# A change to a kernel

A Trainium2 kernel in raw Bass for eight cores. Each change is traced through the code before it is run; then its result is given, and at the end why.

## The inputs

From the reference program:

~~~python
D_MODEL = 1024
BATCH = 1
SEQ = 1024
DEPTH = 1
CTX_LEN = 256
GRID_W = 64
MLA_HEADS = 16
QK_NOPE = 64
QK_ROPE = 32
V_DIM = 64
Q_LORA = 256
KV_LORA = 128
ROPE_PAIRS = QK_ROPE // 4
ROPE_BASE = 10000.0
Q_BLOCK = 128
ATTN_SCALE = (QK_NOPE + QK_ROPE) ** -0.5
D_INNER = 2 * D_MODEL
SSM_HEAD_DIM = 64
SSM_HEADS = D_INNER // SSM_HEAD_DIM
SSM_GROUPS = 8
D_STATE = 128
D_CONV = 5
CHUNK = 128
CONV_DIM = D_INNER + 2 * SSM_GROUPS * D_STATE
D_FF = 4 * D_MODEL
N_MOD = 6
EPS = 1e-6
IN_SPLITS = (Q_LORA, KV_LORA, QK_ROPE, D_INNER, CONV_DIM, 2 * SSM_HEADS, D_MODEL, D_MODEL)
D_IN_PROJ = Q_LORA + KV_LORA + QK_ROPE + D_INNER + CONV_DIM + 2 * SSM_HEADS + 2 * D_MODEL
kernel_name = "hybrid_mla_ssd_dit_block"
~~~

The reference program's inputs, by name, type and shape, before any split over the cores:

~~~text
x: float32 [1, 1024, 1024]
c: float32 [1, 1024]
ctx: float32 [1, 256, 1024]
c_ctx: float32 [1024]
norm1_g: float32 [1, 1024]
norm2_g: float32 [1, 1024]
w_mod: float32 [1, 1024, 6144]
b_mod: float32 [1, 6144]
w_in: float32 [1, 1024, 8672]
q_a_g: float32 [1, 256]
w_uq: float32 [1, 256, 1536]
kv_a_g: float32 [1, 128]
w_ukv: float32 [1, 128, 2048]
qk_q_g: float32 [1, 96]
qk_k_g: float32 [1, 96]
conv_w: float32 [1, 5, 4096]
conv_b: float32 [1, 4096]
dt_bias: float32 [1, 2, 32]
a_log: float32 [1, 2, 32]
d_skip: float32 [1, 2, 32]
ssm_norm_g: float32 [1, 2048]
w_proj_a: float32 [1, 1024, 1024]
w_proj_b: float32 [1, 2048, 1024]
w_out: float32 [1, 1024, 1024]
w_mlp1: float32 [1, 1024, 4096]
w_mlp2: float32 [1, 4096, 1024]
~~~

## The kernel

This version passes the check below. Parts that the changes do not touch are left out, as marked.

~~~python
from contextlib import ExitStack
import numpy as np
import concourse.bass as bass
from concourse import mybir
F32 = mybir.dt.float32
F32R = mybir.dt.float32r
ALU = mybir.AluOpType
ACT = mybir.ActivationFunctionType
AX_X = mybir.AxisListType.X
CORES = 8
P = 128
D = 1024
KD = D // P
NLAT, NCTX = 1024, 256
NTOK = NLAT + NCTX
LT, CT = NLAT // P, NCTX // P
NT = LT + CT
OWN = CT
# ... lines 19 to 21 left out
HEADS, NOPE, ROPE, VD = 16, 64, 32, 64
# ... lines 23 to 26 left out
SH, GROUPS, DS = 32, 8, 128
# ... lines 28 to 30 left out
TAPS = 5
PAD = TAPS // 2
TPAD = P + 2 * PAD
# ... lines 34 to 53 left out
        self.eng, self.sem, self.n = eng, sem, 0
# ... lines 55 to 65 left out
    def sem(self, name):
        return self.nc.alloc_semaphore(name=name)
def root(pool, step, out, squares, width, minus_half):
    step(pool.tensor_scalar(squares, squares, 1.0 / width, EPS, ALU.mult, ALU.add))
# ... lines 70 to 81 left out
def norm_in(k, block, keep, hH, hL, hown, load_more, raw, raw_in, first_hi, first_lo):
# ... lines 83 to 85 left out
    with ExitStack() as st:
        sb = lambda n, s, dt=F32: k.sb(st, n, s, dt)
        sem = lambda n: k.sem("n_" + n)
# ... lines 89 to 112 left out
        def _(sp):
            sp.dma_start(cT[:], io["cvec"]).then_inc(c_in, 16)
            n_wm = t = n_front = 0
            for kind in LOADS:
# ... lines 117 to 124 left out
                else:
                    if t >= X_RING:
                        sp.wait_ge(turned, KD // 2 * ((t - X_RING) // 2 + 1))
                    src = io["ctx"][t * P:(t + 1) * P] if t < CT else io["x"][(t - CT) * P:(t - CT + 1) * P]
# ... lines 129 to 188 left out
        def _(dve):
# ... lines 190 to 192 left out
            dve.tensor_reduce(sel[:], ident.rearrange("p (j s) -> p s j", j=P // QUAD)[:, 0:2], AX_X, ALU.add).then_inc(sel_ok, 1)
# ... lines 194 to 198 left out
            def scale(t):
# ... lines 200 to 202 left out
            scale(0)
            scale(1)
# ... lines 205 to 210 left out
            step_v(dve.tensor_tensor(modT[:], raw_mod, bcast(bT[:].unsqueeze(2), 2 * KD, 2), ALU.add))
            s = modT[:, KD:]
            step_v(dve.tensor_scalar(s, s, 1.0, None, ALU.add))
            dve.tensor_tensor(s, s, bcast(n1[:].unsqueeze(2), KD, 2), ALU.mult).then_inc(mod_ok, 1)
            n_.scale = scale
# ... lines 216 to 229 left out
        def evac_a(act, r):
# ... lines 231 to 234 left out
            for bank in (0, 2):
                act.wait_ge(turned, KD // 2 * r + bank + 1)
                for kt in (2 * bank, 2 * bank + 1):
                    ins = act.activation(hT[:, r % H_RING, kt], turned_part(kt), ACT.Identity, scale=modT[:, KD + kt, s:s + 1], bias=modT[:, kt, s:s + 1])
            ins.then_inc(ev_a, 1)
        def evac_v(dve, r):
# ... lines 241 to 244 left out
            for bank in (1, 3):
                dve.wait_ge(turned, KD // 2 * r + bank + 1)
                for kt in (2 * bank, 2 * bank + 1):
                    ins = dve.tensor_scalar(hT[:, r % H_RING, kt], turned_part(kt), modT[:, KD + kt, s:s + 1], modT[:, kt, s:s + 1], ALU.mult, ALU.add)
# ... lines 249 to 288 left out
def item_of(g, what):
    return SMALL_ITEMS + CQ_ITEMS + GROUP_ITEMS * g + ("xs0", "xs1", "B", "z0", "z1").index(what)
def slot_of(i):
    return min(i, 2) if i < SMALL_ITEMS + CQ_ITEMS + 1 else (i - 2) % FRONT_SPLIT
def before_in_slot(i):
    return i - 1 if i < SMALL_ITEMS + CQ_ITEMS + 1 else i - 5 if i < SMALL_ITEMS + CQ_ITEMS + 3 else i - FRONT_SPLIT
def job_of(g, ct, seg=0):
    return JOB_GROUP + JOBS_PER_GROUP * g + len(SEGS) * ct + seg
def turn_numbers():
    order = [("ckv", 0, j) for j in range(3)]
    for it in range(GROUPS):
        if it >= 1:
            order += [("B", it - 1, j) for j in range(3)]
        if it >= 2:
            order.append(("u", it - 2, 0))
        order += [("xs0", it, j) for j in range(3)] + [("xs1", it, j) for j in range(3)]
    order += [("B", GROUPS - 1, j) for j in range(3)] + [("u", GROUPS - 2, 0), ("u", GROUPS - 1, 0)]
    return {x: n for n, x in enumerate(order)}
TURN = turn_numbers()
def ssd_params(k, st):
    sb = lambda n, s: k.sb(st, n, s)
    return ([sb(n, [P, 2 * SH]) for n in ("bias", "nega")]
            + [sb("skip2", [P, 2, SH]), sb("conv", [P, GROUPS, 4, TAPS + 1]), sb("gains", [P, GROUPS, 2]), sb("gT", [P, 3]), sb("gr", [P, ROPE])])
def load_params(k, act, params, par_in):
    io = k.io
    bias, nega, skip2, conv, gains, gT, gr = params
    loads = [(dst, src.partition_broadcast(P)) for dst, src in (
        (bias[:], io["dt_bias"]), (nega[:], io["a_log"]), (skip2[:].rearrange("p d h -> p (d h)"), io["d_skip"]), (gr[:], io["k_rope_gain"]))]
    for dst, src in loads + [(conv[:], io["conv"]), (gains[:], io["ssm_gain"]), (gT[:], io["c_gain"])]:
        act.dma_start(dst, src).then_inc(par_in, 16)
def ssd(k, block, norm, params, par_in, keep, hH, hL, hown, cqT, ckvT, kr, uT, raw, raw_in, wH, wL, hi_ok, lo_ok):
    nc, io, last = k.nc, k.io, Handed()
    const, eps = keep["const"], keep["eps"]
    bias, nega, skip2, conv, gains, gT, gr = params
    ident = const[:, K_IDENT:K_IDENT + P]
    masks = const[:, K_MASKS:K_EDGE].rearrange("p (m n) -> p m n", m=4)
    edge = const[:, K_EDGE:K_SCAN].rearrange("p (s t x) -> p s t x", s=2, t=NT)
    scan = const[:, K_SCAN:K_ALL]
    N = NT * 2 * SH
    with ExitStack() as st:
        sb = lambda n, s, dt=F32: k.sb(st, n, s, dt)
        sem = lambda n: k.sem("s_" + n)
        xw = sb("xw", [P, XW_RING, 2 * GC])
        tk = sb("tk", [P, NT, GC + DS])
        wc = sb("wc", [P, KD, P])
        ones = sb("ones", [P, P])
        skip = sb("skip", [P, SH])
        W = sb("W", [P, NT, 2, SH])
        DT, EA = (sb(n, [P, 2, SH]) for n in ("DT", "EA"))
        DA = [sb(n, [P, 2, SH], F32R) for n in ("DAH", "DAL")]
        ends = sb("ends", [P, 2, P], F32R)
        pre = sb("pre", [P, NT, TPAD])
        cv = sb("cv", [P, 2, NTOK])
        preC = sb("preC", [P, TPAD])
        cvC = sb("cvC", [P, P])
        H = sb("H", [P, 2 * GC])
        EC = sb("EC", [P, R * P])
        both = sb("both", [P, 2, R * P])
        sr = [sb(n, [P, 2, R * P], F32R) for n in ("srH", "srL")]
        cbm = ones
        xo = sb("xo_s", [P, GC])
        t1 = sb("t1", [P, 2, GC])
        xd = sb("xd", [P, GC])
        zs = sb("zs", [P, 2, GC])
        u = sb("u", [P, GC])
        ss = sb("ss_s", [P, 3, 2 * NT + 1])
        ssu = sb("ss_u", [P, 3])
        ps = k.banks(st, "ps_ssd")
        v, m, e, l, u_t, dA = (tk[:].rearrange("p t n -> p (t n)")[:, j * N:(j + 1) * N] for j in range(6))
        cs = xw[:].rearrange("p s n -> p (s n)")[:, 0:NT * KV_W].rearrange("p (t n) -> p t n", t=NT)
        cq = xw[:].rearrange("p s n -> p (s n)")[:, NT * KV_W:NT * KV_W + QL]
        cvf = cv[:].rearrange("p a n -> p (a n)")
        ka, kb = (cvf[:, j * LT * ROPE:(j + 1) * LT * ROPE].rearrange("p (t x) -> p t x", t=LT) for j in range(2))
        rope = cvf[:, 2 * LT * ROPE:4 * LT * ROPE].rearrange("p (a t x) -> p a t x", a=2, t=LT)
        junk = t1[:, 0]
        wc_in, rope_in, cq_mm, cq_ev, first_used = sem("wc_in"), sem("rope_in"), sem("cq_mm"), sem("cq_ev"), sem("first_used")
        ring_mm, ring_ev, dt_ev = sem("ring_mm"), sem("ring_ev"), sem("dt_ev")
# ... lines 366 to 372 stand in the diff
        usq_ok, rs_ok, un_ok, z_mm, z_ev, pads = sem("usq_ok"), sem("rs_ok"), sem("un_ok"), sem("z_mm"), sem("z_ev"), sem("pads")
        chain_v, chain_a, chain_p = sem("chain_v"), sem("chain_a"), sem("chain_p")
        h = (hH, hL)
        w = (wH, wL)
        def piece(i, k_rows):
            return [t[:, slot_of(i)].rearrange("p (k n) -> p k n", k=k_rows) for t in w]
        def wait_piece_used(eng, i):
            if i == 0:
                eng.wait_ge(first_used, 1)
            elif i < SMALL_ITEMS:
                eng.wait_ge(ring_mm, NT)
            elif i < SMALL_ITEMS + CQ_ITEMS:
                eng.wait_ge(cq_mm, i - SMALL_ITEMS + 1)
            else:
                g, j = divmod(i - SMALL_ITEMS - CQ_ITEMS, GROUP_ITEMS)
                if j < 3:
                    eng.wait_ge(ring_mm, job_of(g, j, len(SEGS) - 1) + 1)
                else:
                    eng.wait_ge(z_mm, g + 1)
        def per_head(ap, n=R):
# ... lines 393 to 398 stand in the diff
        def _(sp):
            def load(i):
                sp.wait_ge(lo_ok, i - FRONT_RAW + 1)
                sp.dma_start(raw[:, i % FRONT_RAW], io["w_front"][i]).then_inc(raw_in[i % FRONT_RAW], 16)
            for g in range(GROUPS):
                for what in ("xs0", "xs1", "B"):
                    load(item_of(g, what))
                if g >= 1:
                    sp.wait_ge(ring_mm, job_of(g - 1, 3) + 1)
                else:
                    norm.wait_left(sp)
                sp.dma_start(wc[:].rearrange("p k n -> p (k n)"), io["w_c"][g]).then_inc(wc_in, 16)
                for what in ("z0", "z1"):
                    load(item_of(g, what))
        @block.tensor
        def _(pe):
            def ring(n):
                if n >= 3:
                    if n - 3 < NT:
                        pe.wait_ge(dt_ev, n - 2)
                    else:
                        pe.wait_ge(ring_ev, n - 3 - NT + 1)
                return ps[:, n % 3]
            def turn_bank(*job):
                n = TURN[job]
                if n >= 2:
                    pe.wait_ge(turn_ev, n - 1)
                return ps[:, 4 + n % 2]
            def small_part(t, a, b, halves=range(2)):
                for half, kk in ((half, kk) for half in halves for kk in range(KD // 2)):
                    k_all = half * KD // 2 + kk
                    ins = pe.matmul(ps[:, t % 3, 0:SMALL_W], h[a][:, k_all, t * P:(t + 1) * P], piece(half, KD // 2)[b][:, kk],
                                    start=k_all == 0 and (a, b) == SMALL_PARTS[0], stop=k_all == KD - 1 and (a, b) == SMALL_PARTS[-1])
                return ins
            def cq_own(half):
                if half == 0:
                    norm.wait_split(pe, OWN // 2)
                pe.wait_ge(lo_ok, SMALL_ITEMS + half + 1)
                wp = piece(SMALL_ITEMS + half, KD // 2)
                for kk in range(KD // 2):
                    k_all = half * KD // 2 + kk
                    for a, b in PARTS:
                        ins = pe.matmul(ps[:, 3, 0:QL], h[a][:, k_all, OWN * P:(OWN + 1) * P], wp[b][:, kk],
                                        start=k_all == 0 and (a, b) == PARTS[0], stop=k_all == KD - 1 and (a, b) == PARTS[-1])
                ins.then_inc(cq_mm, 1)
            def small():
                last = len(RANGES) - 1
                for r, (t0, t1) in enumerate(RANGES):
                    for t in (t0, t1 - 1):
                        norm.wait_rounded(pe, t)
                        ring(t)
                        if r < last or t == t0:
                            if t == 0:
                                pe.wait_ge(hi_ok, SMALL_ITEMS)
                            small_part(t, *SMALL_PARTS[0])
                            if t == 0:
                                pe.wait_ge(lo_ok, SMALL_ITEMS)
                            small_part(t, *SMALL_PARTS[1])
                        if t == (t1 - 1 if r == 0 else t0) and r < last:
                            norm.turn_pair(r + 1)
                    norm.wait_split(pe, r)
                    if r < last:
                        for t in (t0, t1 - 1):
                            small_part(t, *SMALL_PARTS[2]).then_inc(ring_mm, 1)
                        if r >= last - CQ_ITEMS:
                            cq_own(r - last + CQ_ITEMS)
                    else:
                        small_part(t0, *SMALL_PARTS[2]).then_inc(ring_mm, 1)
                        for halves in ((0,), (1,)):
                            for a, b in SMALL_PARTS:
                                ins = small_part(t1 - 1, a, b, halves)
                            ins.then_inc(first_used if halves == (0,) else ring_mm, 1)
            def stream(g, ct, segs=SEG_ALL):
                i = item_of(g, ("xs0", "xs1", "B")[ct])
                pe.wait_ge(lo_ok, i + 1)
                wp = piece(i, KD)
                for seg in segs:
                    tok, width = SEGS[seg]
                    o = ring(job_of(g, ct, seg))
# ... lines 478 to 504 left out
            def turn_compressed():
                pe.wait_ge(sc_ok, 1)
                for j in range(3):
# ... lines 508 to 512 left out
                    ins.then_inc(turn_mm, 1)
# ... lines 514 to 521 left out
            def turn_rows(g, ct, cuts=TURN_ALL):
                what = ("xs0", "xs1", "B")[ct]
                pe.wait_ge(xb_ok, 4 * g + ct + 1)
                row = cv[:, (3 * g + ct) % 2]
                for j in cuts:
# ... lines 527 to 530 left out
                    ins.then_inc(turn_mm, 1)
            def state(g, begin=0, end=len(STATE_TILES)):
                if g >= 1 and begin == 0:
                    pe.wait_ge(t1_ok, g)
                for n in range(begin, end):
                    t = STATE_TILES[n]
                    if n == 0 or t in (TURN_CUTS[1][0], TURN_CUTS[2][0]):
                        j = [a <= t < b for a, b in TURN_CUTS].index(True)
                        pe.wait_ge(turn_ev, TURN["B", g, j] + 1)
# ... lines 540 to 551 left out
            def own_states(g):
                pe.wait_ge(xb_ok, 4 * g + 4)
                if g >= 1:
                    pe.wait_ge(cbm_ok, g)
                pe.matmul(ps[:, 3, GC:GC + P], cv[:, (3 * g + 2) % 2, OWN * P:(OWN + 1) * P], cvC[:], start=True, stop=True).then_inc(cb_mm, 1)
# ... lines 557 to 559 left out
                ins.then_inc(yo_mm, 1)
            def own_y(g):
                pe.wait_ge(ec_ok, g + 1)
                pe.wait_ge(xo_ok, g + 1)
                for r in range(R):
                    ins = pe.matmul(ps[:, 7, r * P:(r + 1) * P], EC[:, r * P:(r + 1) * P], xo[:, r // 2 * P:(r // 2 + 1) * P], start=True, stop=True)
                ins.then_inc(y_mm, 1)
            def turn_u(g):
                pe.wait_ge(un_ok, g + 1)
                o = turn_bank("u", g, 0)
                for c in range(2):
                    ins = pe.transpose(o[:, c * P:(c + 1) * P], u[:, c * P:(c + 1) * P], ident)
                ins.then_inc(turn_mm, 1)
            small()
            for g in range(GROUPS):
                stream(g, 0, (0, 1))
                if g >= 1:
                    turn_rows(g - 1, 2, (0, 1))
                stream(g, 0, (2,))
                if g >= 1:
                    turn_rows(g - 1, 2, (2,))
                    state(g - 1, 0, STATE_FIRST)
                stream(g, 1, (0,))
                if g >= 1:
                    state(g - 1, STATE_FIRST)
                if g >= 2:
                    turn_u(g - 2)
                stream(g, 1, (1, 2))
                if g == 0:
                    turn_compressed()
                    decays()
                if g >= 1:
                    own_decays(g - 1)
                    own_states(g - 1)
                turn_rows(g, 0, (0, 1))
                stream(g, 2, (0,))
                turn_rows(g, 0, (2,))
                stream(g, 2, (1, 2))
                if g == GROUPS - 1:
                    z_own(g)
                c_own(g)
                if g >= 1:
                    own_y(g - 1)
                turn_rows(g, 1, (0, 1))
                if g < GROUPS - 1:
                    z_own(g)
                turn_rows(g, 1, (2,))
            last.turn_rows, last.state, last.own_decays, last.own_states, last.own_y, last.turn_u = turn_rows, state, own_decays, own_states, own_y, turn_u
        @block.scalar
        def _(act):
            step = Chain(act, chain_a)
            def hi(i):
                act.wait_ge(raw_in[i % FRONT_RAW], 16 * (i // FRONT_RAW + 1))
                if i >= FRONT_SPLIT:
                    wait_piece_used(act, before_in_slot(i))
                act.activation(wH[:, slot_of(i)], raw[:, i % FRONT_RAW], ACT.Copy).then_inc(hi_ok, 1)
            def rows_in(g, ct, segs=SEG_ALL):
                for seg in segs:
                    tok, width = SEGS[seg]
                    n = job_of(g, ct, seg)
                    act.wait_ge(ring_mm, n + 1)
                    if seg == 0 and (g or ct):
                        act.wait_ge(conv_ok, 4 * g + ct if ct else 4 * g - 1)
                    act.activation(pre[:, tok // P:(tok + width) // P, PAD:PAD + P],
                                   ps[:, n % 3, 0:width].rearrange("p (t n) -> p t n", n=P), ACT.Copy).then_inc(ring_ev, 1)
            def c_in(g):
                n = job_of(g, 3)
                act.wait_ge(ring_mm, n + 1)
                if g >= 1:
                    act.wait_ge(conv_ok, 4 * g)
                act.activation(preC[:], ps[:, n % 3, 0:TPAD], ACT.Copy).then_inc(ring_ev, 1)
            def state_out(g):
                act.wait_ge(st_mm, len(STATE_TILES) * (g + 1))
# ... lines 633 to 638 stand in the diff
                act.activation(row, row, ACT.Silu).then_inc(xb_ok, 1)
            def turned(*job):
                n = TURN[job]
                act.wait_ge(turn_mm, n + 1)
                return ps[:, 4 + n % 2]
            def rows_turned(g, ct, cuts=TURN_ALL):
                what = ("xs0", "xs1", "B")[ct]
                if g == 0 and ct == 0:
                    act.wait_ge(tab_ok, 1)
                if g >= 1 and ct == 0:
                    act.wait_ge(xd_ok, g)
                if g >= 1 and ct == 2:
                    act.wait_ge(st_mm, len(STATE_TILES) * g)
                for j in cuts:
                    t0, t1_ = TURN_CUTS[j]
                    o = turned(what, g, j)
                    act.activation(tk[:, t0:t1_, ct * P:(ct + 1) * P], o[:, 0:(t1_ - t0) * P].rearrange("p (t n) -> p t n", n=P),
                                   ACT.Copy).then_inc(turn_ev, 1)
            def compressed_squares(begin, end):
                act.wait_ge(dt_ev, NT)
                kinds = ((KVL, 0), (ROPE, KVL))
                for t in range(begin, end):
                    for j, (width, c0) in enumerate(kinds):
                        step(act.activation(junk[:, 0:width], cs[:, t, c0:c0 + width], ACT.Square, accum_out=ss[:, 0, j * NT + t:j * NT + t + 1]))
            def compressed_norm():
                step(act.activation(junk, cq, ACT.Square, accum_out=ss[:, 0, 2 * NT:]))
                for cols, width in ((slice(0, NT), KVL), (slice(NT, 2 * NT), ROPE), (slice(2 * NT, 2 * NT + 1), QL)):
                    step(act.activation(ss[:, 1, cols], ss[:, 0, cols], ACT.Ln, bias=eps[:], scale=1.0 / width))
                act.activation(ss[:, 2], ss[:, 1], ACT.Exp, scale=-0.5).then_inc(rs_c, 1)
            def compressed_out():
                for j in range(3):
                    o = turned("ckv", 0, j)
                    n_kv = min(4, NT - 4 * j)
                    ins = act.activation(ckvT[:, 4 * j * P:(4 * j + n_kv) * P], o[:, 0:n_kv * P], ACT.Copy, scale=gT[:, 2:3])
                    for c in range(4 - n_kv):
                        ins = act.activation(cqT[:, c], o[:, (n_kv + c) * P:(n_kv + c + 1) * P], ACT.Copy, scale=gT[:, c:c + 1])
                    ins.then_inc(turn_ev, 1)
            def tables():
                for d in range(2):
                    act.wait_ge(dec_mm, d + 1)
                    act.activation(W[:, :, d], ps[:, 6 + d, 0:NT * SH].rearrange("p (c h) -> p c h", c=NT), ACT.Exp)
                    act.activation(EA[:, d], ps[:, 6 + d, NT * SH:(NT + 1) * SH], ACT.Exp).then_inc(act_ok, 1)
            def own_decay(g):
                act.wait_ge(seg_mm, g + 1)
                if g >= 1:
                    act.wait_ge(y_mm, g)
                act.activation(EC[:], ps[:, 7], ACT.Exp).then_inc(e_ok, 1)
            def masked(g, part):
                if g == 0:
                    act.wait_ge(dve_ok, 2)
                else:
                    act.wait_ge(seg_mm, g)
                for d in range(2):
                    mask = masks[:, (UP, LOW)[d]]
                    for r in range(R):
                        ins = act.activation(sr[part][:, d, r * P:(r + 1) * P], mask, ACT.Copy, scale=DA[part][:, d, g * R + r:g * R + r + 1].bitcast(F32))
                ins.then_inc(sr_ok, 1)
            def own_norm(g):
                act.wait_ge(u_ok, g + 1)
                if g >= 1:
                    act.wait_ge(un_ok, g)
                act.activation(junk, u[:], ACT.Square, accum_out=ssu[:, 0:1]).then_inc(usq_ok, 1)
            def u_out(g):
                o = turned("u", g, 0)
                for c in range(2):
                    ins = act.activation(uT[:, 2 * g + c], o[:, c * P:(c + 1) * P], ACT.Copy, scale=gains[:, g, c:c + 1])
                ins.then_inc(turn_ev, 1)
            def z_in(g):
                act.wait_ge(z_mm, g + 1)
                if g >= 2:
                    act.wait_ge(u_ok, g - 1)
                act.activation(zs[:, g % 2], ps[:, 3, 0:GC], ACT.Silu).then_inc(z_ev, 1)
            for r in range(len(RANGES)):
                norm.evac_a(act, r)
                norm.rounded(act, r)
                for t in range(2, 6) if r == 0 else range(*RANGES[r + 2]) if r + 2 < len(RANGES) else ():
                    norm.square(t)
                if r == 0:
                    for i in range(SMALL_ITEMS, SMALL_ITEMS + CQ_ITEMS):
                        act.wait_ge(lo_ok, i - FRONT_RAW + 1)
                        act.dma_start(raw[:, i % FRONT_RAW], io["w_front"][i]).then_inc(raw_in[i % FRONT_RAW], 16)
                if r == 1:
                    hi(2)
                if r == 3:
                    hi(3)
            hi(item_of(0, "xs0"))
            norm.wait_left(act)
            act.dma_start(rope, io["rope"]).then_inc(rope_in, 16)
            act.wait_ge(par_in, 16 * len(params))
            act.activation(nega[:], nega[:], ACT.Exp).then_inc(act_ok, 1)
            act.wait_ge(dve_ok, 1)
            act.activation(e, e, ACT.Exp).then_inc(act_ok, 1)
            act.wait_ge(act_ok, 2)
            act.activation(l, e, ACT.Ln, bias=1.0).then_inc(act_ok, 1)
            act.wait_ge(cq_mm, CQ_ITEMS)
            act.activation(cq, ps[:, 3, 0:QL], ACT.Copy).then_inc(cq_ev, 1)
            act.wait_ge(cq_ev, 1)
            hi(item_of(0, "xs1"))
            hi(item_of(0, "B"))
            compressed_squares(0, NT // 2)
            rows_in(0, 0, (0,))
            compressed_squares(NT // 2, NT)
            compressed_norm()
            for g in range(GROUPS):
                if g >= 1:
                    rows_in(g, 0, (0,))
                rows_in(g, 0, (1,))
                if g >= 1:
                    rows_turned(g - 1, 2, (0, 1))
                rows_in(g, 0, (2,))
                if g >= 1:
                    rows_turned(g - 1, 2, (2,))
                hi(item_of(g, "z0"))
                if g >= 1:
# ... lines 753 to 764 stand in the diff
                    own_decay(g - 1)
                rows_turned(g, 0, (0, 1))
                silu(g, 1)
                rows_in(g, 2, (0,))
                rows_turned(g, 0, (2,))
                masked(g, 0)
                rows_in(g, 2, (1,))
                masked(g, 1)
# ... lines 773 to 778 stand in the diff
                rows_turned(g, 1, (2,))
                if g + 1 < GROUPS:
                    hi(item_of(g + 1, "xs1"))
                    hi(item_of(g + 1, "B"))
                silu(g, 2)
                silu(g, 3)
                if g >= 1:
                    own_norm(g - 1)
            last.rows_turned, last.own_decay, last.own_norm, last.u_out, last.state_out = rows_turned, own_decay, own_norm, u_out, state_out
        @block.vector
        def _(dve):
            step = Chain(dve, chain_v)
            four = lambda a: a.rearrange("p (c d h) -> p c d h", c=NT, d=2)
            def small_out(t):
                dve.wait_ge(ring_mm, t + 1)
                o = ps[:, t % 3]
                dve.tensor_copy(cs[:, t], o[:, 0:KV_W])
                dve.tensor_tensor(v[:, t * 2 * SH:(t + 1) * 2 * SH], o[:, KV_W:KV_W + 2 * SH], bias[:], ALU.add).then_inc(dt_ev, 1)
            def tables_first():
                dve.wait_ge(dt_ev, NT)
                step(dve.tensor_scalar(m, v, 0.0, None, ALU.max))
                step(dve.tensor_scalar(e, v, -1.0, None, ALU.mult))
                dve.tensor_tensor(e, e, v, ALU.min).then_inc(dve_ok, 1)
                dve.wait_ge(act_ok, 1)
                step(dve.tensor_scalar(nega[:], nega[:], -1.0, None, ALU.mult))
                for d, end in enumerate((SLOW, SUP)):
                    dve.tensor_copy(ends[:, d], masks[:, end])
                dve.tensor_tensor(skip[:], skip2[:, 0], skip2[:, 1], ALU.add)
                dve.wait_ge(act_ok, 2)
                step(dve.tensor_scalar(u_t, e, 1.0, -1.0, ALU.add, ALU.add))
                step(dve.tensor_scalar(v, u_t, 0.0, None, ALU.is_equal))
                step(dve.tensor_tensor(u_t, u_t, v, ALU.add))
                step(dve.reciprocal(u_t, u_t))
                dve.wait_ge(act_ok, 3)
                step(dve.tensor_tensor(l, l, v, ALU.add))
                step(dve.tensor_tensor(l, l, e, ALU.mult))
                step(dve.tensor_tensor(l, l, u_t, ALU.mult))
                step(dve.tensor_tensor(m, l, m, ALU.add))
                step(dve.tensor_tensor(dA.rearrange("p (c h) -> p c h", c=NT), m.rearrange("p (c h) -> p c h", c=NT),
                                       bcast(nega[:].unsqueeze(1), NT, 2 * SH), ALU.mult))
                step(dve.tensor_tensor(per_head(e, 2 * NT), per_head(dA, 2 * NT), bcast(scan.unsqueeze(2), 2 * NT, SH), ALU.mult))
                step(dve.memset(u_t, 0.0))
                total, over = four(e), four(u_t)
                fwd = [t for t in reversed(STATE_TILES)]
                bwd = [t for t in STATE_TILES if t > OWN] + [0, 1]
                for n in range(1, len(STATE_TILES)):
                    for d, order in enumerate((fwd, bwd)):
                        ins = dve.tensor_tensor(over[:, order[n], d], over[:, order[n - 1], d], total[:, order[n - 1], d], ALU.add)
                    step(ins)
                dve.tensor_copy(DT[:], four(m)[:, OWN])
                step(dve.tensor_copy(DA[0][:], four(dA)[:, OWN]))
                split(dve, DA[1][:], four(dA)[:, OWN], DA[0][:]).then_inc(dve_ok, 1)
            def compressed_scale():
                dve.wait_ge(rs_c, 1)
                dve.tensor_tensor(cs[:, :, 0:KVL], cs[:, :, 0:KVL], bcast(ss[:, 2, 0:NT].unsqueeze(2), NT, KVL), ALU.mult)
                dve.tensor_scalar(cq, cq, ss[:, 2, 2 * NT:], None, ALU.mult).then_inc(sc_ok, 1)
                step(dve.tensor_tensor(kr[:], cs[:, :, KVL:], bcast(ss[:, 2, NT:2 * NT].unsqueeze(2), NT, ROPE), ALU.mult))
                step(dve.tensor_tensor(kr[:], kr[:], bcast(gr[:].unsqueeze(1), NT, ROPE), ALU.mult))
                dve.wait_ge(rope_in, 16)
                dve.tensor_tensor(ka, kr[:, CT:], rope[:, 0], ALU.mult)
# ... lines 839 to 866 stand in the diff
                        step(ins)
                ins.then_inc(conv_ok, 1)
            def own_masked(g):
                dve.wait_ge(cb_mm, g + 1)
                if g >= 1:
                    dve.wait_ge(ec_ok, g)
                dve.tensor_copy(cbm[:], ps[:, 3, GC:GC + P]).then_inc(cbm_ok, 1)
            def own_coefficients(g):
                dve.wait_ge(cbm_ok, g + 1)
                dve.wait_ge(e_ok, g + 1)
                dve.wait_ge(mix_ok, g + 1)
                step(dve.tensor_tensor(EC[:], EC[:], both[:, 0], ALU.mult))
                dve.tensor_tensor(per_head(EC[:]), per_head(EC[:]), bcast(cbm[:].unsqueeze(1), R, P), ALU.mult).then_inc(ec_ok, 1)
                dve.wait_ge(yo_mm, g + 1)
                if g >= 1:
                    dve.wait_ge(s2_ok, g)
                for d in range(2):
                    ins = dve.tensor_tensor(per_head(t1[:, d]), per_head(ps[:, 6, d * GC:(d + 1) * GC]),
                                            bcast(EA[:, d, g * R:(g + 1) * R].unsqueeze(2), R, HP), ALU.mult)
                ins.then_inc(t1_ok, 1)
            def own_gated(g):
                dve.wait_ge(y_mm, g + 1)
                dve.wait_ge(s2_ok, g + 1)
                if g >= 1:
                    dve.wait_ge(turn_mm, TURN["u", g - 1, 0] + 1)
                quads = lambda a: a.rearrange("p (a q x) -> p a q x", a=R // 2, x=HP)
                dve.tensor_tensor(quads(u[:]), y_cols(ps[:, 7]), quads(xd[:]), ALU.add).then_inc(y_read, 1)
                dve.wait_ge(y_read, g + 1)
                dve.wait_ge(z_ev, g + 1)
                dve.tensor_tensor(u[:], u[:], zs[:, g % 2], ALU.mult).then_inc(u_ok, 1)
            def own_scaled(g):
                dve.wait_ge(rs_ok, g + 1)
                dve.tensor_scalar(u[:], u[:], ssu[:, 1:2], None, ALU.mult).then_inc(un_ok, 1)
            dve.wait_ge(par_in, 16 * len(params))
            norm.evac_v(dve, 0)
            norm.first_lo(dve, 1)
            norm.left(dve, 0)
            for t in range(*RANGES[1]):
                norm.scale(t)
            for r in range(1, len(RANGES)):
                norm.evac_v(dve, r)
                if r + 1 < len(RANGES):
                    for t in range(*RANGES[r + 1]):
                        norm.scale(t)
                for t in range(*RANGES[r - 1]):
                    small_out(t)
                norm.left(dve, r)
            for t in range(*RANGES[-1]):
                small_out(t)
            norm.wait_left(dve)
            dve.memset(ones[:], 1.0).then_inc(ones_ok, 1)
            dve.memset(pre[:, 0, 0:PAD], 0.0)
            dve.memset(pre[:, 1, PAD + P:], 0.0).then_inc(pads, 1)
            tables_first()
            compressed_scale()
            for g in range(GROUPS):
                convolve(g, 0)
                if g >= 1:
                    own_masked(g - 1)
                else:
                    tables_last()
                convolve(g, 1)
                if g >= 1:
                    own_coefficients(g - 1)
                convolve(g, 2)
                if g >= 1:
                    own_gated(g - 1)
                convolve(g, 3)
                if g >= 1:
                    own_scaled(g - 1)
            last.own_masked, last.own_coefficients, last.own_gated, last.own_scaled = own_masked, own_coefficients, own_gated, own_scaled
        @block.gpsimd
        def _(pool):
            step = Chain(pool, chain_p)
# ... lines 941 to 943 left out
            def halos(g, ct):
                pool.wait_ge(ring_ev, job_of(g, ct, len(SEGS) - 1) + 1 - NT)
                if g == 0 and ct == 0:
                    pool.wait_ge(pads, 1)
                last, first, n = slice(P, P + PAD), slice(PAD, 2 * PAD), NT - 1
                pool.tensor_tensor(pre[:, CT + 1:, 0:PAD], pre[:, CT:n, last], edge[:, 0, CT + 1:], ALU.mult)
                pool.tensor_tensor(pre[:, CT, 0:PAD], pre[:, n, last], edge[:, 0, CT], ALU.mult)
                pool.tensor_tensor(pre[:, 1, 0:PAD], pre[:, 0, last], edge[:, 0, 1], ALU.mult)
                pool.tensor_tensor(pre[:, CT:n, PAD + P:], pre[:, CT + 1:, first], edge[:, 1, CT:n], ALU.mult)
                pool.tensor_tensor(pre[:, n, PAD + P:], pre[:, CT, first], edge[:, 1, n], ALU.mult)
                pool.tensor_tensor(pre[:, 0, PAD + P:], pre[:, 1, first], edge[:, 1, 0], ALU.mult).then_inc(halo_ok, 1)
            def halos_c(g):
                pool.wait_ge(ring_ev, job_of(g, 3) + 1 - NT)
                pool.tensor_tensor(preC[:, 0:PAD], preC[:, 0:PAD], edge[:, 0, OWN], ALU.mult)
                pool.tensor_tensor(preC[:, PAD + P:], preC[:, PAD + P:], edge[:, 1, OWN], ALU.mult).then_inc(halo_ok, 1)
            def weighted(g):
                for j in range(3):
                    pool.wait_ge(turn_ev, TURN["xs1", g, j] + 1)
# ... lines 962 to 979 left out
            def mixed(g):
# ... lines 981 to 986 left out
                pool.tensor_tensor(both[:, 0], both[:, 0], both[:, 1], ALU.add).then_inc(mix_ok, 1)
            def own_sum(g):
                pool.wait_ge(t1_ok, g + 1)
                pool.wait_ge(xd_ok, g + 1)
                step(pool.tensor_tensor(xd[:], xd[:], t1[:, 0], ALU.add))
                pool.tensor_tensor(xd[:], xd[:], t1[:, 1], ALU.add).then_inc(s2_ok, 1)
# ... lines 993 to 1003 left out
            for g in range(GROUPS):
# ... lines 1005 to 1018 left out
                if g + 1 < GROUPS:
                    lo(item_of(g + 1, "xs0"))
                halos_c(g)
                if g + 1 < GROUPS:
                    lo(item_of(g + 1, "xs1"))
# ... lines 1024 to 1029 left out
        def wait_over(eng):
            eng.wait_ge(turn_ev, TURN["u", GROUPS - 1, 0] + 1)
# ... lines 1032 to 1070 left out
def attention(k, block, mixer, keep, cqT, ckvT, kr, attT, modrows, tail_raw, tail_in):
# ... lines 1072 to 1074 left out
    with ExitStack() as st:
        sb = lambda n, s, dt=F32: k.sb(st, n, s, dt)
        sem = lambda n: k.sem("a_" + n)
# ... lines 1078 to 1286 left out
        def _(act):
# ... lines 1288 to 1306 left out
            def query_rstd():
                act.wait_ge(qred_ok, 1)
                for cols, width in ((slice(0, HEADS), NOPE), (slice(HEADS, 2 * HEADS), ROPE)):
                    ins = act.activation(ssq[:, 1, cols], ssq[:, 0, cols], ACT.Ln, bias=eps[:], scale=1.0 / width)
                step(ins)
                act.activation(ssq[:, 0], ssq[:, 1], ACT.Exp, scale=-0.5).then_inc(qrs_ok, 1)
            def key_rstd(p):
                act.wait_ge(red_ok, p + 1)
                act.wait_ge(kst_ok, p)
                step(act.activation(ssk[:, 0], ssk[:, 0], ACT.Ln, bias=eps[:], scale=1.0 / NOPE))
                act.activation(ssk[:, 1], ssk[:, 0], ACT.Exp, scale=-0.5).then_inc(rs_ok, 1)
# ... lines 1318 to 1322 left out
            def q_turned(j):
                o = taken(act, "qturn", j)
                act.activation(QT[0:QKD, 4 * j:4 * j + 4], o[0:QKD].rearrange("p (h n) -> p h n", h=4), ACT.Copy, scale=gT[0:QKD, 0:1]).then_inc(ev_a, 1)
            def key_turned(p, h, j):
                o = taken(act, "turn", p, h, j)
                t0, t1 = SCORE_CUTS[j]
                act.activation(KT[0:QKD, p % 2, h, t0 * P:t1 * P], o[0:QKD, 0:(t1 - t0) * P], ACT.Copy, scale=gT[0:QKD, 1:2]).then_inc(ev_a, 1)
            def probabilities(p, x):
# ... lines 1331 to 1335 left out
                act.activation(pT[:, n % PT_RING, 0:width], ps[:, 5 + n % 2, 0:width], ACT.Exp, scale=SCALE).then_inc(exp_ok, 1)
            def late_product(n, i):
# ... lines 1338 to 1341 left out
                act.activation(prod[:, i], late[:, x % LATE_RING, 0], ACT.Copy, scale=act_c[:, 2 * i, 0:1]).then_inc(prod_ok, 1)
# ... lines 1343 to 1388 left out
        def _(dve):
# ... lines 1390 to 1392 left out
            for h in range(2):
                dve.tensor_copy(kst[:, :, h, NOPE:], kr[:])
# ... lines 1395 to 1400 left out
            def q_reduce():
                rows2 = sqq.rearrange("p (h x) -> p h x", h=HEADS)
                dve.wait_ge(qsq_ok, 1)
                dve.tensor_reduce(ssq[:, 0, 0:HEADS], rows2[:, :, 0:NOPE], AX_X, ALU.add)
                dve.tensor_reduce(ssq[:, 0, HEADS:], rows2[:, :, NOPE:], AX_X, ALU.add).then_inc(qred_ok, 1)
# ... lines 1406 to 1412 left out
            def q_scale():
# ... lines 1414 to 1421 left out
                dve.tensor_tensor(rot, qa, qb, ALU.add).then_inc(q_ok, 1)
                dve.wait_ge(q_ok, 1)
            def key_reduce(p):
# ... lines 1425 to 1427 left out
                dve.tensor_reduce(ssk[:, 0], sq[:].rearrange("p (n x) -> p n x", x=NOPE), AX_X, ALU.add).then_inc(red_ok, 1)
# ... lines 1429 to 1446 left out
            def late_product(n, i):
                x = LATE_ITEMS * n + i
                dve.wait_ge(prod_ok, x + 1)
                dve.scalar_tensor_tensor(prod[:, i], late[:, x % LATE_RING, 1], act_c[:, 2 * i + 1, 0:1], prod[:, i], ALU.mult, ALU.add).then_inc(both_ok, 1)
            def late_row(n):
# ... lines 1452 to 1454 left out
                dve.tensor_tensor(modrows[:, n], o, modrows[:, n], ALU.add).then_inc(ev_v, 1)
# ... lines 1456 to 1513 left out
        def _(pool):
# ... lines 1515 to 1535 left out
            def late_part(n):
                if n >= 1:
                    pool.wait_ge(job_mm, AJOB["late", n - 1] + 1)
                for i in range(1, LATE_ITEMS):
# ... lines 1540 to 1542 left out
                    pool.tensor_tensor(part, prod[:, 0] if i == 1 else part, prod[:, i], ALU.add).then_inc(part_ok, 1)
# ... lines 1544 to 1591 left out
def tail(k, block, mixer, att, keep, hown, uT, attT, modrows, raw_kept, raw_in):
# ... lines 1593 to 1595 left out
    with ExitStack() as st:
        sb = lambda n, s, dt=F32: k.sb(st, n, s, dt)
        sem = lambda n: k.sem("e_" + n)
# ... lines 1599 to 1795 left out
        def _(dve):
# ... lines 1797 to 1833 left out
            step(dve.tensor_scalar(scale2, scale2, 1.0, None, ALU.add))
            step(dve.tensor_tensor(scale2, scale2, n2[:], ALU.mult))
            for half in range(HALVES):
# ... lines 1837 to 1840 left out
                dve.tensor_tensor(mg[:, cols], mg[:, cols], sig[:, 2 + half], ALU.add).then_inc(mg_ok, 1)
# ... lines 1842 to 1846 left out
            for half in range(HALVES):
# ... lines 1848 to 1851 left out
                dve.tensor_tensor(x1[:, cols], x1[:, cols], xo[:, cols], ALU.add).then_inc(x1_ok, 1)
# ... lines 1853 to 1857 left out
            for half in range(HALVES):
                cols = slice(half * 512, half * 512 + 512)
                dve.scalar_tensor_tensor(mg[:, cols], mg[:, cols], ss[:, 2:3], shift2[:, cols], ALU.mult, ALU.add).then_inc(xn_ok, 1)
# ... lines 1861 to 1877 left out
            for half in range(HALVES):
                cols = slice(half * 512, half * 512 + 512)
                step(dve.tensor_tensor(mg[:, cols], ps[:, 4 + half], gate2[:, cols], ALU.mult))
                dve.tensor_tensor(x1[:, cols], x1[:, cols], mg[:, cols], ALU.add).then_inc(out_ok, 1)
        @block.gpsimd
        def _(pool):
            step = Chain(pool, chain_p)
            pool.wait_ge(sqr_ok, 2)
            step(pool.tensor_tensor(ss[:, 0:1], ss[:, 0:1], ss[:, 1:2], ALU.add))
            root(pool, step, ss[:, 2:3], ss[:, 0:1], D, keep["minus_half"]).then_inc(rs_ok, 1)
def build(nc, io):
    k = Ctx(nc, io)
    with ExitStack() as top:
# ... lines 1891 to 1894 left out
        kr = k.sb(top, "kr", [P, NT, ROPE])
        uT = k.sb(top, "uT", [P, 2 * GROUPS, P])
        params, params_in = ssd_params(k, top), k.sem("s_par_in")
        with nc.Block() as block:
            with ExitStack() as st:
# ... lines 1900 to 1911 left out
                mixer = ssd(k, block, norm, params, params_in, keep, hH, hL, hown, cqT, ckvT, kr, uT, raw, raw_in, wH, wL, hi_ok, lo_ok)
# ... lines 1913 to 1916 left out
            att = attention(k, block, mixer, keep, cqT, ckvT, kr, attT, modrows, tail_raw, tail_in)
# ... lines 1918 to 1920 left out
def _constants(core):
# ... lines 1922 to 1928 left out
    edge[0, 1:CT] = edge[1, :CT - 1] = 1
    scan[:CT] = 1
    for j, c in enumerate(chunk):
        edge[0, CT + j], edge[1, CT + j] = c > 0, c < LT - 1
        scan[CT + j] = c < own, c > own
# ... lines 1934 to 1979 left out
def _handed(x, mirrored):
# ... lines 1981 to 1989 left out
    cw = x["conv_w"][0][turn].T.reshape(4 * GROUPS, P, TAPS)
    conv = np.concatenate([cw, x["conv_b"][0].reshape(4 * GROUPS, P, 1)], -1)
    tiles = np.stack([np.stack([conv[2 * g], conv[2 * g + 1], conv[2 * GROUPS + g], conv[3 * GROUPS + g]], 0) for g in range(GROUPS)], 0)
    return {
        "w_front": np.concatenate(front, 0),
        "conv": np.ascontiguousarray(tiles.transpose(2, 0, 1, 3)),
# ... lines 1996 to 2019 left out
~~~

## The check

Each version is built for the chip and then run in the instruction-level simulator with its race detector on. The run must end, and the outputs must be finite and agree with the reference within bounds. A version can fail by a data race, a semaphore race, a deadlock, NaN or inf, wrong values, a read of memory that it has not written, or a refusal by the build. The simulator fills memory that was never written with NaN and refuses most reads of bytes that still belong to an earlier tile.

## Change 1, to the kernel above

~~~diff
--- before.py
+++ after.py
@@ -366,7 +366,7 @@
         turn_mm, turn_ev = sem("turn_mm"), sem("turn_ev")
         dve_ok, act_ok, dec_mm, tab_ok, rs_c, sc_ok, ones_ok = (
             sem(n) for n in ("dve_ok", "act_ok", "dec_mm", "tab_ok", "rs_c", "sc_ok", "ones_ok"))
-        halo_ok, conv_ok, xb_ok = sem("halo_ok"), sem("conv_ok"), sem("xb_ok")
+        halo_ok, kr_ok, tap_ok, conv_ok, xb_ok = sem("halo_ok"), sem("kr_ok"), sem("tap_ok"), sem("conv_ok"), sem("xb_ok")
         xw_ok, st_mm, xd_ok, xo_ok, mix_ok, sr_ok, h_ok = (sem(n) for n in ("xw_ok", "st_mm", "xd_ok", "xo_ok", "mix_ok", "sr_ok", "h_ok"))
         seg_mm, e_ok, cb_mm, cbm_ok, ec_ok = (sem(n) for n in ("seg_mm", "e_ok", "cb_mm", "cbm_ok", "ec_ok"))
         yo_mm, t1_ok, s2_ok, y_mm, y_read, u_ok = (sem(n) for n in ("yo_mm", "t1_ok", "s2_ok", "y_mm", "y_read", "u_ok"))
@@ -393,6 +393,8 @@
             return ap.rearrange("p (r x) -> p r x", r=n)
         def y_cols(ap):
             return ap.rearrange("p (a q x) -> p a q x", a=R // 2, x=HP)[:, :, 0:4:3]
+        def row_tiles(g, ct):
+            return cv[:, (3 * g + ct) % 2].rearrange("p (t n) -> p t n", n=P)
         def group_heads(tab, g):
             return tab[:, :, g * R:(g + 1) * R]
         @block.sync
@@ -633,6 +635,18 @@
                 if g >= 1:
                     act.wait_ge(yo_mm, g)
                 act.activation(H[:], ps[:, 6], ACT.Copy).then_inc(h_ok, 1)
+            def first_tap(g, ct):
+                act.wait_ge(halo_ok, 4 * g + ct + 1)
+                if ct == 0 and g == 0:
+                    act.wait_ge(kr_ok, 1)
+                if ct == 0 and g >= 1:
+                    act.wait_ge(turn_mm, TURN["xs1", g - 1, 2] + 1)
+                if ct == 1 and g >= 1:
+                    act.wait_ge(cb_mm, g)
+                if ct == 2:
+                    act.wait_ge(turn_mm, TURN["xs0", g, 2] + 1)
+                cw = conv[:, g, ct]
+                act.activation(row_tiles(g, ct), pre[:, :, 0:P], ACT.Identity, scale=cw[:, 0:1], bias=cw[:, TAPS:TAPS + 1]).then_inc(tap_ok, 1)
             def silu(g, ct):
                 act.wait_ge(conv_ok, 4 * g + ct + 1)
                 row = cv[:, (3 * g + ct) % 2] if ct < 3 else cvC[:]
@@ -753,12 +767,14 @@
                     state_out(g - 1)
                 if g == 0:
                     compressed_out()
+                first_tap(g, 0)
                 silu(g, 0)
                 rows_in(g, 1, (0,))
                 if g >= 2:
                     u_out(g - 2)
                 rows_in(g, 1, (1, 2))
                 hi(item_of(g, "z1"))
+                first_tap(g, 1)
                 if g == 0:
                     tables()
                 if g >= 1:
@@ -773,6 +789,7 @@
                 rows_in(g, 2, (2,))
                 if g + 1 < GROUPS:
                     hi(item_of(g + 1, "xs0"))
+                first_tap(g, 2)
                 c_in(g)
                 rows_turned(g, 1, (0, 1))
                 z_in(g)
@@ -839,28 +856,23 @@
                 halves = lambda a: a.rearrange("p t (x h y) -> p (t x) h y", x=2, h=2)
                 for hf in range(2):
                     step(dve.tensor_tensor(halves(kb)[:, :, hf], halves(kr[:, CT:])[:, :, 1 - hf], halves(rope[:, 1])[:, :, hf], ALU.mult))
-                step(dve.tensor_tensor(kr[:, CT:], ka, kb, ALU.add))
+                dve.tensor_tensor(kr[:, CT:], ka, kb, ALU.add).then_inc(kr_ok, 1)
             def tables_last():
                 dve.wait_ge(act_ok, 5)
                 flat = W[:].rearrange("p c d h -> p (c d h)")
                 step(dve.tensor_tensor(flat, flat, m, ALU.mult))
                 dve.tensor_tensor(per_head(flat, 2 * NT), per_head(flat, 2 * NT), bcast(scan.unsqueeze(2), 2 * NT, SH), ALU.mult).then_inc(tab_ok, 1)
             def convolve(g, ct):
-                dve.wait_ge(halo_ok, 4 * g + ct + 1)
+                cw = conv[:, g, ct]
                 if ct == 3:
+                    dve.wait_ge(halo_ok, 4 * g + 4)
                     if g >= 1:
                         dve.wait_ge(yo_mm, g)
                     out, tap_at = cvC[:], lambda j: preC[:, j:j + P]
+                    step(dve.tensor_scalar(out, tap_at(0), cw[:, 0:1], cw[:, TAPS:TAPS + 1], ALU.mult, ALU.add))
                 else:
-                    if ct == 0 and g >= 1:
-                        dve.wait_ge(turn_mm, TURN["xs1", g - 1, 2] + 1)
-                    if ct == 1 and g >= 1:
-                        dve.wait_ge(cb_mm, g)
-                    if ct == 2:
-                        dve.wait_ge(turn_mm, TURN["xs0", g, 2] + 1)
-                    out, tap_at = cv[:, (3 * g + ct) % 2].rearrange("p (t n) -> p t n", n=P), lambda j: pre[:, :, j:j + P]
-                cw = conv[:, g, ct]
-                step(dve.tensor_scalar(out, tap_at(0), cw[:, 0:1], cw[:, TAPS:TAPS + 1], ALU.mult, ALU.add))
+                    dve.wait_ge(tap_ok, 3 * g + ct + 1)
+                    out, tap_at = row_tiles(g, ct), lambda j: pre[:, :, j:j + P]
                 for tap in range(1, TAPS):
                     ins = dve.scalar_tensor_tensor(out, tap_at(tap), cw[:, tap:tap + 1], out, ALU.mult, ALU.add)
                     if tap < TAPS - 1:
~~~

### Trace

1. The diff, hunk by hunk.
   - Semaphores `kr_ok` and `tap_ok` are added.
   - `row_tiles(g, ct)` names `cv` row (3g+ct)%2, viewed as [P, 10, 128].
   - `first_tap(g, ct)` is a new ACT op. It reads `pre[:, :, 0:P]` and `conv`, writes `cv`, and waits on `halo_ok`, `kr_ok`, `turn_mm` and `cb_mm`.
   - ACT calls `first_tap(g,0)` before `silu(g,0)`, `first_tap(g,1)` after `hi(item_of(g, "z1"))`, and `first_tap(g,2)` before `c_in(g)`.
   - The DVE `kr` add increments `kr_ok` in place of its chained step.
   - `convolve` drops its first tap for ct 0..2 and waits on `tap_ok` there. It keeps everything for ct 3.

2. Operand legality and value. ACT computes func(scale·in+bias), with scale and bias allowed as [P,1] operands. `evac_a` already uses `ACT.Identity` in that form. Both shapes are [128, 10, 128] fp32 in SBUF. The result is x·w0+b, as `tensor_scalar` with mult and add gave. The Trainium skill's ScalarE page says scale and bias are applied as one fused multiply-add, so only rounding moves. The value is sound.

3. Counts. `tap_ok` rises once per `first_tap`, 3 per group: g=0 gives 1,2,3, g=3 gives 10,11,12, and g=7 gives 22,23,24. DVE waits 3g+ct+1, so (0,0) waits 1, (3,1) waits 11 and (7,2) waits 24. `halo_ok` rises 4 per group on Pool. ACT waits 4g+ct+1 and DVE waits 4g+4 for C, so (7,2) waits 31 and C waits 32. Only ACT raises `tap_ok`, only the one DVE op raises `kr_ok`, and the printed increments of `halo_ok` are Pool's. No wait can be met by a substitute increment.

4. Does ACT read `pre` before it is complete? `rows_in` writes the middle columns and raises `ring_ev`. `halos` waits `ring_ev` for the last segment, writes the edges and raises `halo_ok`. ACT waits that, so its own earlier writes are ordered through Pool as well. The two zero pads come from DVE memsets with `pads`, which Pool waits on before its first halo. `conv` arrives by DMA, and ACT waits `par_in` at `16 * len(params)` before its first use. Every byte has a writer that has finished.

5. Does DVE lose the halo ordering, since it no longer waits `halo_ok` for ct<3? Pool's `halo_ok` precedes the ACT op, and the completion of that op raises `tap_ok`. Taps 1..4 follow that wait, so they see both `pre` and the first sum in `cv`. The wait closes it transitively.

6. Is `pre` overwritten too early? The next rows' segment 0 waits `conv_ok`: 4g+1 for ct=1, 4g+2 for ct=2, and 4g-1 for ct=0 of the next group. Each value is raised by the last tap, which itself follows `first_tap`. For g=0, ct=1 the wait is 1. For g=7, ct=0 it is 27, the end of (6,2). Both engines that read it for the taps are covered.

7. `cv` reuse.
   - Row 3g previously held (g-1,1). The moved wait `TURN["xs1", g - 1, 2] + 1` covers all its transposes, because PE matmuls complete in order.
   - Row 3g+1 previously held B of g-1. `cb_mm` at g follows both the B transposes and the own-block matmul.
   - Row 3g+2 previously held xs0 of g, and `TURN["xs0", g, 2] + 1` covers it.
   - The earlier in-place `silu` of each row precedes its PE reads through `xb_ok`. DVE's taps on that row precede `silu` through `conv_ok`.
   
   All three removed DVE waits reappear on ACT.

8. `cv` at g=0 also holds the rotary tables. `ka` and `kb` take 2·8·32=512 floats and `rope` takes 512 more, so floats 0..1023 lie inside row 0's 1280. `first_tap(0,0)` writes row 0. It waits `kr_ok`, which the last op reading `ka` and `kb` raises. The reads of `rope` come earlier, and the `step` on `kb` precedes the add. Row 1 is free of these. Without the chained step, does a later DVE read of `kr` lack an order? The Trainium skill's VectorE page warns that a same-engine read-after-write needs a semaphore. Here ACT waits `kr_ok`, then raises `tap_ok`, and DVE waits `tap_ok` in `convolve(0,0)`. The attention copy of `kr` comes far later on DVE, so it is ordered.

9. Can ACT stall at `first_tap(0,0)`? It needs `kr_ok`, hence `rs_c` from `compressed_norm()` and `rope_in` from the DMA, both earlier on ACT. `halo_ok` 1 needs `rows_in(0,0)`, also earlier. `compressed_out()` before it needs PE past `stream(0,1)`. Those three jobs need the ring banks of (0,0), which are already evacuated, and `lo_ok` for xs1, whose `hi(item_of(0, "xs1"))` is earlier on ACT. `silu(0,0)` then waits DVE, which waits `tap_ok`, already issued. No cycle.

10. `first_tap(0,1)` now precedes `tables()`, and DVE's `tables_last()` waits `act_ok` 5 from it. `first_tap(0,1)` needs `halo_ok` 2, from `rows_in(0,1)`, which needs `conv_ok` 1. DVE reaches that before `tables_last()`. ACT does not need DVE past `tables_last()` there, so the order resolves.

11. `first_tap(g,1)` for g≥1, e.g. g=3, waits `cb_mm` 3. PE issues that in `own_states(2)`, after `stream(3,1,(1,2))`. `own_states(2)` waits `xb_ok` 12 (`silu(2,3)`, previous iteration) and `cbm_ok` 2 (`own_masked(1)`, DVE iteration 2). `masked(2, ...)` was also in the previous iteration. ACT's `own_decay(2)` follows `first_tap(3,1)`; DVE needs its `e_ok` only in `own_coefficients(2)`, after `convolve(3,1)`. The printed waits form no loop. Parts of `own_decays` and of Pool's loop body are left out.

12. `first_tap(g,2)` waits `halo_ok` 4g+3 and the xs0 turn. `rows_in(g,2)` and `rows_turned(g,0,(2,))` are earlier on ACT. `c_in(g)` follows, but `halos_c` is a later Pool increment than `halos(g,2)`. If Pool runs `own_sum(g-1)` first, it needs `t1_ok` g. That needs `own_decay(g-1)` and `tap_ok` 3g+2, both already issued by ACT. At g=7 the same holds, without the next group's `hi`. Pool's `lo` for z1 would need `hi(z1)`, which stands before `first_tap(g,1)`.

13. For C, the first `tensor_scalar` keeps its step, its `halo_ok` wait and its `yo_mm` wait, so `cvC` and `preC` are as before. Two more semaphores are taken; the hardware has 256 and the total cannot be formed from the printed lines. SBUF does not grow.

14. Weighing. No fault follows from the printed lines. The riskiest new access is ACT's write to `cv` row 0 at g=0 over the rotary tables, closed by `act.wait_ge(kr_ok, 1)`. The remaining risk is a wait in Pool's unprinted order that depends on ACT work now behind a `first_tap`. The forecast is a pass.

Verdict before the run: it passes the check (chance of passing: 88 in 100).

### Result

The version passed the check. It also gave the right result on a Trainium2 chip.

## Why change 1 passed

A near version failed with a data race:

~~~text
RaceCondition: Single-core race (core 0)
WRITE(cv) without proper synchronization with prior op READ(cv) which is DVE instruction #112, but this WRITE is only synchronized with DVE instructions through #109.
Prior Instruction I-4720 : DVE TensorTensor wait:S[s_rope_in]>=16 out=[dt.float32@cv_set:[[2560, 128], [1, 256]]] in=[dt.float32@kr_set+64:[[320, 128], [1, 256]], dt.float32@cv_set+512:[[2560, 128], [1, 256]]] op=AluOpType.mult 
[cut]
~~~

From that version to this one:

~~~diff
--- before.py
+++ after.py
@@ -367,5 +367,5 @@
         dve_ok, act_ok, dec_mm, tab_ok, rs_c, sc_ok, ones_ok = (
             sem(n) for n in ("dve_ok", "act_ok", "dec_mm", "tab_ok", "rs_c", "sc_ok", "ones_ok"))
-        halo_ok, tap_ok, conv_ok, xb_ok = sem("halo_ok"), sem("tap_ok"), sem("conv_ok"), sem("xb_ok")
+        halo_ok, kr_ok, tap_ok, conv_ok, xb_ok = sem("halo_ok"), sem("kr_ok"), sem("tap_ok"), sem("conv_ok"), sem("xb_ok")
         xw_ok, st_mm, xd_ok, xo_ok, mix_ok, sr_ok, h_ok = (sem(n) for n in ("xw_ok", "st_mm", "xd_ok", "xo_ok", "mix_ok", "sr_ok", "h_ok"))
         seg_mm, e_ok, cb_mm, cbm_ok, ec_ok = (sem(n) for n in ("seg_mm", "e_ok", "cb_mm", "cbm_ok", "ec_ok"))
@@ -638,4 +638,6 @@
             def first_tap(g, ct):
                 act.wait_ge(halo_ok, 4 * g + ct + 1)
+                if ct == 0 and g == 0:
+                    act.wait_ge(kr_ok, 1)
                 if ct == 0 and g >= 1:
                     act.wait_ge(turn_mm, TURN["xs1", g - 1, 2] + 1)
@@ -855,5 +857,5 @@
                 for hf in range(2):
                     step(dve.tensor_tensor(halves(kb)[:, :, hf], halves(kr[:, CT:])[:, :, 1 - hf], halves(rope[:, 1])[:, :, hf], ALU.mult))
-                step(dve.tensor_tensor(kr[:, CT:], ka, kb, ALU.add))
+                dve.tensor_tensor(kr[:, CT:], ka, kb, ALU.add).then_inc(kr_ok, 1)
             def tables_last():
                 dve.wait_ge(act_ok, 5)
~~~

The change moves the first convolution tap from DVE to ACT, so the first write of each `cv` row crosses engines. The place most easily broken is group 0, row 0. `ka`, `kb` and `rope` are views of `cvf`: 2·8·32 = 512 floats for the first two and 512 for `rope`, floats 0 to 1023 of `cv`. Row 0 covers floats 0 to 1279. While DVE wrote the first tap, the chained steps of `compressed_scale()` stood between the table reads and that write. ACT does not wait on them.

`act.wait_ge(kr_ok, 1)` in `first_tap(0, 0)` closes it. The increment sits on `dve.tensor_tensor(kr[:, CT:], ka, kb, ALU.add)`, the last DVE reader of those bytes, which follows the chained `kb` steps.

The near version had neither the wait nor the increment; its add was a chained `step`. Its message names a WRITE of `cv` against a READ by a DVE TensorTensor that waits on `s_rope_in` and reads `cv_set+512`. That is the `ka` product reading `rope[:, 0]`. The writer is not named in the part shown, but the only wait that the repair adds stands in `first_tap(0, 0)`, and the next ACT write of row 0, `silu(0, 0)`, already waits for `conv_ok`. ACT's latest order on DVE before that write comes from `compressed_out()`, whose `turn_mm` wait follows PE's wait on `sc_ok`. The `cq` scaling that raises `sc_ok` is three DVE operations before the `ka` product, which fits a write synchronized only through #109, short of #112. The rule is the message's: a write needs a synchronized order after an earlier read.

The trace in hindsight. The forecast was right. Step 8 decided it: it found the tables under row 0 (512 + 512 floats inside 1280) and closed the write with `kr_ok`. The near version's race confirms that this wait is needed.

One list is incomplete. Step 12 says `t1_ok` at g "needs `own_decay(g-1)` and `tap_ok` 3g+2, both already issued by ACT". Those two are issued, but `t1_ok` is raised in `own_coefficients`, after `convolve(g, 1)`, behind waits on `cbm_ok`, `mix_ok`, `yo_mm` and, from the second group's own part on, `s2_ok` as well.

Steps 9 to 12 rested partly on left-out lines of Pool's loop, `own_decays` and PE; step 14 named Pool's order as its remaining doubt. The passing run settles that no stall occurs there, and the chip run gave the right result.

To carry over. When the first write of a buffer moves to another engine, list every alias of its bytes, including setup-time tables used only once, and find a wait on the last reader of each. The old engine's chained steps no longer order the write.
